# A change to a kernel

A Trainium2 kernel in Tile for eight cores. Each change is traced through the code before it is run; then its result is given, and at the end why.

## The inputs

From the reference program:

~~~python
D_MODEL = 2048
BATCH = 1
SEQ = 256
DEPTH = 1
GRID_W = 64
MEM_LEN = 256
EPS = 1e-6
NA_HEADS = 8
NA_HEAD_DIM = 128
NA_WIDTH = NA_HEADS * NA_HEAD_DIM
NA_ROWS_MAX = 8
NA_COLS = 16
MLA_HEADS = 8
MLA_Q_RANK = 512
MLA_KV_RANK = 256
MLA_NOPE_DIM = 128
MLA_ROPE_DIM = 64
MLA_V_DIM = 128
MLA_QK_DIM = MLA_NOPE_DIM + MLA_ROPE_DIM
MLA_WIDTH = MLA_HEADS * MLA_V_DIM
ROPE_THETA = 10000.0
Q_BLOCK = 128
D_MIX = NA_WIDTH + MLA_WIDTH
IN_WIDTH = 3 * NA_WIDTH + MLA_Q_RANK + MLA_KV_RANK + MLA_ROPE_DIM
X_HEADS = 4
X_HEAD_DIM = D_MODEL // X_HEADS
D_FF = ((8 * D_MODEL + 3 * 256 - 1) // (3 * 256)) * 256
kernel_name = "hybrid_natten_mla_encoder"
_drawn_inputs = setup_float32
def setup_float32(seed: int = 0) -> dict:
    key = jax.random.key(0)
    ks = jax.random.split(key, 24)
    def dense(k, shape, fan_in):
        return jax.random.normal(k, shape, jnp.float32) * (fan_in ** -0.5)
    def gain(k, shape):
        return 1.0 + 0.02 * jax.random.normal(k, shape, jnp.float32)
    L = DEPTH
    return {
        "x": jax.random.normal(ks[0], (BATCH, SEQ, D_MODEL), jnp.float32),
        "mem": jax.random.normal(ks[1], (BATCH, MEM_LEN, D_MODEL), jnp.float32),
        "ln_mix": gain(ks[2], (L, D_MODEL)),
        "w_in": dense(ks[3], (L, D_MODEL, IN_WIDTH), D_MODEL),
        "q_norm": gain(ks[4], (L, MLA_Q_RANK)),
        "kv_norm": gain(ks[5], (L, MLA_KV_RANK)),
        "w_uq": dense(ks[6], (L, MLA_Q_RANK, MLA_HEADS * MLA_QK_DIM), MLA_Q_RANK),
        "w_ukv": dense(ks[7], (L, MLA_KV_RANK, MLA_HEADS * (MLA_NOPE_DIM + MLA_V_DIM)), MLA_KV_RANK),
        "na_rpb": 0.1 * jax.random.normal(ks[8], (L, NA_HEADS, 2 * NA_ROWS_MAX - 1, 2 * NA_COLS - 1), jnp.float32),
        "na_out_norm": gain(ks[9], (L, NA_WIDTH)),
        "mla_out_norm": gain(ks[10], (L, MLA_WIDTH)),
        "w_out": dense(ks[11], (L, D_MIX, D_MODEL), D_MIX),
        "ln_mem": gain(ks[12], (L, D_MODEL)),
        "mem_norm": gain(ks[13], (L, D_MODEL)),
        "w_xq": dense(ks[14], (L, D_MODEL, D_MODEL), D_MODEL),
        "w_xk": dense(ks[15], (L, D_MODEL, D_MODEL), D_MODEL),
        "w_xv": dense(ks[16], (L, D_MODEL, D_MODEL), D_MODEL),
        "w_xo": dense(ks[17], (L, D_MODEL, D_MODEL), D_MODEL),
        "ln_ffn": gain(ks[18], (L, D_MODEL)),
        "w_gate": dense(ks[19], (L, D_MODEL, D_FF), D_MODEL),
        "w_up": dense(ks[20], (L, D_MODEL, D_FF), D_MODEL),
        "w_down": dense(ks[21], (L, D_FF, D_MODEL), D_FF),
        "final_norm": gain(ks[22], (D_MODEL,)),
    }
def setup_float32(seed=0):
    import zlib
    import numpy as np
    out = dict(_drawn_inputs(seed))
    spreads = {}
    factors = {'q_norm': 5.442,
     'kv_norm': 3.457,
     'na_out_norm': 5.333,
     'mla_out_norm': 5.487,
     'ln_mem': 8.0,
     'mem_norm': 8.0,
     'ln_ffn': 5.115,
     'final_norm': 2.828}
    for name, (base, spread) in spreads.items():
        noise = np.random.default_rng([zlib.crc32(name.encode()), seed]).standard_normal(out[name].shape)
        drawn = base * np.exp(spread * noise) if base else spread * noise
        out[name] = __import__('jax').numpy.asarray(drawn.astype(out[name].dtype))
    for name, factor in factors.items():
        out[name] = (out[name] * factor).astype(out[name].dtype)
    return out
def setup_inputs():
    return {k: jnp.asarray(v).astype(jnp.bfloat16) for k, v in setup_float32(0).items()}
~~~

## The kernel

This version passes the check below. Parts that the changes do not touch are left out, as marked.

~~~python
import numpy as np
from concourse import mybir, bass
F16 = mybir.dt.float16
F32 = mybir.dt.float32
BF = mybir.dt.bfloat16
AF = mybir.ActivationFunctionType
OP = mybir.AluOpType
AX = mybir.AxisListType
ALL = ("core_a", "core_b", "hbm")
EPS = 1e-6
def input_shard_spec():
    col = (None, None, ALL)
    return {
        "w_uq": col, "w_ukv": col, "w_out": col,
        "w_xq": col, "w_xk": col, "w_xv": col, "w_xo": col,
        "w_gate": col, "w_up": col, "w_down": (None, ALL, None),
        "na_rpb": (None, ALL, None, None),
        "na_out_norm": (None, ALL), "mla_out_norm": (None, ALL),
        "ln_mem": (None, ALL), "ln_ffn": (None, ALL),
    }
def _tables():
    i = np.arange(128)
# ... lines 23 to 25 left out
    rope = np.concatenate([np.tile(cos, (4, 1)), np.tile(np.concatenate([sin, -sin], 0), (2, 1))], 1)
# ... lines 27 to 31 left out
    R, p = i // 16, i % 16
# ... lines 33 to 36 left out
    J = np.zeros((128, 128), np.float16)
# ... lines 38 to 51 left out
def _pack(d):
    off, o = {}, 0
    for k, v in d.items():
        off[k] = (o, v.shape[1])
        o += v.shape[1]
    return np.concatenate(list(d.values()), 1), off
def kernel(tc, ins, outs):
    nc = tc.nc
    V, A, T, S, Q = nc.vector, nc.scalar, nc.tensor, nc.sync, nc.gpsimd
    rope_np, s8_np, d16 = _tables()
    b16, o16 = _pack(d16)
    t_rope = nc.inline_tensor(rope_np, name="tabrope")
    t_s8 = nc.inline_tensor(s8_np, name="tabsel8")
    t16 = nc.inline_tensor(b16, name="tab16")
    t_id = nc.inline_tensor(np.eye(128, dtype=np.float16), name="tabid")
    G = [list(range(8))]
    W = {k: v[0] for k, v in ins.items() if k != "final_norm"}
    out = outs[0][0]
    SYNC = mybir.DependencyInfo(mybir.DependencyClass.Sync, mybir.DependencyReason.DATA)
    DEPTH = 4
    ET = mybir.EngineType
    ENG = {ET.PE, ET.Activation, ET.DVE, ET.Pool, ET.SP}
    with tc.sbuf_pool(name="perm", bufs=1) as PP, tc.psum_pool(name="ps", bufs=8) as PSP:
        def psum():
            return PSP.tile([128, 512], F32, name="psb", tag="psb")
        cur = [PP]
        def sb(shape, dt, name, tag=None):
            return cur[0].tile(shape, dt, name=name, tag=tag or name)
        c_all = sb([128, 8, 2, 256], F16, "c_all")
        ssc = sb([8, 256], F32, "ssc")
        y_all = [[sb([128, 8, 128], F16, f"y_all{q}{m}") for m in range(2)] for q in range(2)]
        ssy = [[sb([8, 128], F32, f"ssy{q}{m}") for m in range(2)] for q in range(2)]
        u1_all = [sb([128, 8, 2, 128], F16, f"u1_all{q}") for q in range(2)]
        ss1 = [sb([8, 128], F32, f"ss1{q}") for q in range(2)]
        s_all = [sb([128, 256], F32, f"s_all{q}") for q in range(2)]
        o_all = [sb([128, 8, 16, 16], F16, f"o_all{q}") for q in range(2)]
# ... lines 88 to 91 left out
        f_all = [u1_all[q][:].rearrange("p a b c -> p a (b c)").bitcast(BF) for q in range(2)]
        v_all = sb([128, 8, 2, 256], F16, "v_all")
        shared = [c_all, ssc, *y_all[0], *y_all[1], *ssy[0], *ssy[1], *u1_all, *ss1, *s_all, *o_all, *ss2, *x2r, v_all]
        NS = 40
        with tc.collective(replica_groups=G, shared_outs=[t[:] for t in shared], sems=NS) as cc, tc.manual_schedule(engines=ENG):
            sems = list(cc.sems)
            def xch(dst, src, kind, pat):
                sem = sems.pop(0)
                inc = cc.remote_dma_broadcast_einops(dst, src, remote_sem=sem, **{kind: pat})
                cc.wait_inc(sem, inc, acquire=[dst])
            stream = []
            def wload(dst, src):
                d = S.dma_start(out=dst, in_=src)
                if len(stream) >= DEPTH:
                    tc.add_manual_dep(d.ins, stream[-DEPTH].ins.name, SYNC, reason="bounded DMA queue")
                stream.append(d)
            def rows(ap):
                return ap.rearrange("(k p) c -> p k c", p=128)
            def wload_k(tile, src, step):
                v = rows(src)
                n = v.shape[1]
                for k in range(0, n, step):
                    wload(tile[:, k:k + step, :], v[:, k:k + step, :])
            id16 = sb([128, 128], F16, "id16")
            id32 = sb([128, 128], F32, "id32")
            k16 = sb([128, b16.shape[1]], F16, "k16")
            k8 = sb([8, 4, 128], F32, "k8")
            sel32 = sb([128, 2, 128], F32, "sel32")
            def D(n):
                o, w = o16[n]
                return k16[:, o:o + w]
            w_out = sb([128, 16, 256], BF, "w_out")
            w_xq = sb([128, 16, 256], BF, "w_xq")
# ... lines 125 to 131 left out
            kxT = sb([128, 2, 256], F16, "kxT")
            def rsqrt(dst, src, scale=1.0):
                n = dst.shape[0]
                A.activation(dst, src, AF.Ln, bias=epst[0:n, :], scale=scale)
                A.activation(dst, dst, AF.Exp, scale=-0.5)
            def rstd_bcast(parts, sel, name):
                ps = psum()
                n = 0
                for ssd in parts:
                    w = ssd.shape[1]
                    T.matmul(ps[:, n:n + w], k8[:, sel, :], ssd, start=True, stop=True)
                    n += w
                r = sb([128, n], F32, name)
                rsqrt(r[:], ps[:, 0:n])
                return r
            def softmax_a(ps, name, scale=None):
                nm = sb([128, 1], F32, name + "nm")
                p = sb([128, 256], F16, name + "p")
                rs = sb([128, 1], F32, name + "rs")
                V.reduce_max(nm[:], ps[:, 0:256], axis=AX.X, negate=True)
                if scale is None:
                    A.activation(p[:], ps[:, 0:256], AF.Exp, bias=nm[:], accum_out=rs[:])
                else:
                    V.tensor_tensor(nm[:], nm[:], scale, op=OP.mult)
                    A.activation(p[:], ps[:, 0:256], AF.Exp, bias=nm[:], scale=scale, accum_out=rs[:])
                V.reciprocal(rs[:], rs[:])
                dg = sb([128, 128], F16, name + "dg")
                V.tensor_scalar(dg[:], id16[:], rs[:], None, op0=OP.mult)
                return p, dg, name
            def softmax_b(h):
                p, dg, name = h
                pt = psum()
                pT = sb([128, 2, 128], F16, name + "pT")
                for kt in range(2):
                    T.matmul(pt[:, kt * 128:(kt + 1) * 128], p[:, kt * 128:(kt + 1) * 128], dg[:], start=True, stop=True)
                V.tensor_copy(pT[:].rearrange("p a b -> p (a b)"), pt[:, 0:256])
                return pT
            def ssq_a(src, name):
                t = sb(list(src.shape), BF, "sq" + name)
                A.activation(t[:], src, AF.Square)
                return t
            def ssq_b(t, name, dst):
                shp = list(t.shape)
                ps = psum()
                w = shp[-1]
                if len(shp) == 3:
                    for c in range(shp[1]):
                        T.matmul(ps[0:1, 0:w], onesb[:], t[:, c, :], start=(c == 0), stop=(c == shp[1] - 1))
                else:
                    T.matmul(ps[0:1, 0:w], onesb[:], t[:], start=True, stop=True)
                r = sb([1, w], F32, "ssr" + name)
                cp = V.tensor_copy(r[:], ps[0:1, 0:w])
                xch(dst[:], r[:], "repeat", "R p t -> S (R p) t")
                return cp
            with tc.sbuf_pool(name="early", bufs=1) as EP, tc.sbuf_pool(name="early2", bufs=1) as EQ:
                cur[0] = EP
                w_c = EP.tile([128, 16, 128], BF, name="w_c")
                w_qkv = EP.tile([128, 3, 16, 128], BF, name="w_qkv")
                w_uq = EP.tile([128, 4, 192], BF, name="w_uq")
                w_ukv = EP.tile([128, 2, 256], BF, name="w_ukv")
                rope_t = EP.tile([128, 2, 256], F32, name="rope_t")
                brev = EP.tile([128, 2, 256], BF, name="brev")
                x_sb = EP.tile([128, 2, 2048], BF, name="x_sb", tag="xin")
                jk = EP.tile([128, 1024], BF, name="jk")
                grow = EP.tile([16, 128], BF, name="grow")
                grow2 = EP.tile([32, 128], BF, name="grow2")
                warm = jk
                ones32 = EP.tile([128, 128], F32, name="ones32")
                A.dma_start(out=id16[:], in_=t_id[:, :])
                S.dma_start(out=grow[:], in_=W["ln_mix"].rearrange("(k p) -> k p", p=128))
                for q in range(2):
                    for h in range(2):
                        wload(x_sb[:, q, h * 1024:(h + 1) * 1024], W["x"][q * 128:(q + 1) * 128, h * 1024:(h + 1) * 1024])
                A.preload_act_table_set("natural_log_exp_and_others")
                V.memset(warm[:, 0:512], 0.0)
                V.memset(onesb[:], 1.0)
                V.memset(epst[:], EPS)
                V.memset(grow2[:], 1.0)
                V.memset(ones32[:], 1.0)
                def warm_pe(n):
                    ps = psum()
                    for _ in range(n):
                        T.matmul(ps[:], warm[:, 0:128], warm[:, 0:512], start=True, stop=True)
# ... lines 215 to 220 left out
                    v = W[n].rearrange("(k p) -> k p", p=128)
                    Q.dma_start(out=grow2[r0:r0 + v.shape[0], :], in_=v)
                    r0 += v.shape[0]
                Q.dma_start(out=k8[:].rearrange("p a b -> p (a b)"), in_=t_s8[:, :])
                Q.dma_start(out=k16[:], in_=t16[:, :])
                for r in range(4):
                    Q.dma_start(
                        out=brev[(r % 2) * 64:(r % 2) * 64 + 64, r // 2, :].rearrange("p (a b) -> p a b", a=4),
                        in_=bass.AP(ins["na_rpb"], 31 * (7 - r) - 48, [[1, 64], [31, 4], [1, 64]]))
                spid = S.partition_id()
                coff = 3072 + (spid - spid // 7) * 128 - (spid // 6) * 64
                coff = nc.s_assert_within(coff, 3072, 3776, skip_runtime_bounds_check_because="pid is in range(8)")
                wload_k(w_c, W["w_in"][:, bass.ds(coff, 128)], 4)
                wload_k(w_qkv[:, 0], W["w_in"][:, bass.ds(spid * 128, 128)], 4)
                def gains(src, n, dst):
                    ps = psum()
                    T.matmul(ps[:, 0:n], src[:], id16[0:n, 0:n], start=True, stop=True)
                    V.tensor_copy(dst, ps[:, 0:n])
                def transp(src, q, goff, dst, acts, mid=None):
                    for kg in range(4):
                        ps = psum()
                        for k in range(4):
                            T.matmul(ps[:, k * 128:(k + 1) * 128], src[:, q, (kg * 4 + k) * 128:(kg * 4 + k + 1) * 128], id16[:], start=True, stop=True)
                        nv = 4 - acts[kg]
                        if nv:
                            V.tensor_tensor(dst[:, kg * 4:kg * 4 + nv, q * 128:(q + 1) * 128], ps[:, 0:nv * 128].rearrange("p (a b) -> p a b", a=nv),
                                            g32[:, goff + kg * 4:goff + kg * 4 + nv].unsqueeze(2).broadcast_to([128, nv, 128]), op=OP.mult)
                        if mid is not None:
                            mid(kg)
                        for k in range(nv, 4):
                            kk = kg * 4 + k
                            A.activation(dst[:, kk, q * 128:(q + 1) * 128], ps[:, k * 128:(k + 1) * 128], AF.Copy, scale=g32[:, goff + kk:goff + kk + 1])
                class Stats:
                    def __init__(self, src, name):
                        self.src, self.name = src, name
                        self.s4 = sb([128, 2, 2], F32, "s4" + name)
                        self.s2 = sb([128, 2], F32, "s2" + name)
                    def half(self, q, h):
                        A.activation(jk[:], self.src[:, q, h * 1024:(h + 1) * 1024], AF.Square, accum_out=self.s4[:, q, h:h + 1])
                    def finish(self):
                        V.tensor_tensor(self.s2[:], self.s4[:, :, 0], self.s4[:, :, 1], op=OP.add)
                        ds = EP.tile([128, 2, 128], F32, name="ds" + self.name, tag="ds")
                        for q in range(2):
                            V.tensor_scalar(ds[:, q, :], id32[:], self.s2[:, q:q + 1], None, op0=OP.mult)
                        ps = psum()
                        T.matmul(ps[:, 0:256], ones32[:], ds[:].rearrange("p a b -> p (a b)"), start=True, stop=True)
                        self.row = EP.tile([128, 256], F32, name="Rr" + self.name, tag="Rr")
                        rsqrt(self.row[:], ps[:, 0:256], 1.0 / 2048)
                        rsqrt(self.s2[:], self.s2[:], 1.0 / 2048)
                gains(grow, 16, g32[:, 0:16])
                xT = EQ.tile([128, 16, 256], F16, name="xT", tag="xT")
# ... lines 272 to 274 left out
                    if q == 0:
                        V.tensor_copy(id32[:], id16[:])
                gains(grow2, 32, g32[:, 16:48])
                stx.finish()
                gc = sb([128, 1], F32, "gc")
                vpid = V.partition_id()
                V.tensor_copy(gc[:], g32[:, bass.ds(vpid + 32, 1)])
                gna, gmla = g32[:, 40:41], g32[:, 41:42]
                psc = psum()
                for k in range(16):
                    T.matmul(psc[:, 0:256], w_c[:, k, :], xT[:, k, :], start=(k == 0), stop=(k == 15))
                c32 = sb([128, 256], F32, "c32")
                V.tensor_tensor(c32[:], psc[:, 0:256], stx.row[:], op=OP.mult)
                c_snd = sb([128, 2, 256], F16, "c_snd")
                A.activation(c_snd[:, 0, :], c32[:], AF.Copy, scale=gc[:])
# ... lines 290 to 299 left out
                for k in range(8, 16):
                    T.matmul(ps[:, 0:256], w_qkv[:, 0, k, :], xT[:, k, :], start=False, stop=(k == 15))
                V.scalar_tensor_tensor(qT[:], ps[:, 0:256], 128 ** -0.5, stx.row[:], op0=OP.mult, op1=OP.mult)
                msk = sb([128, 2, 256], BF, "msk")
                for q in range(2):
                    Q.tensor_tensor(msk[:, q, :], brev[:, q, :], D("mask"), op=OP.add)
                wload(w_uq[:], rows(W["w_uq"]))
                tc.add_manual_dep(stream[-1].ins, ssr.ins.name, SYNC, reason="send first")
                wload(w_ukv[:], rows(W["w_ukv"]))
                wload(rope_t[:].rearrange("p a b -> p (a b)"), t_rope[:, :])
                for j in (1, 2):
                    wload_k(w_qkv[:, j], W["w_in"][:, bass.ds(spid * 128 + j * 1024, 128)], 4)
                mem_sb = EP.tile([128, 2, 2048], BF, name="mem_sb", tag="xin")
                for q in range(2):
                    for h in range(2):
                        wload(mem_sb[:, q, h * 1024:(h + 1) * 1024], W["mem"][q * 128:(q + 1) * 128, h * 1024:(h + 1) * 1024])
                xo = EP.tile([128, 2, 256], BF, name="xo")
                wload(xo[:], rows(W["x"][:, bass.ds(spid * 256, 256)]))
                wload_k(w_out, W["w_out"], 4)
                w_xk = EQ.tile([128, 16, 256], BF, name="w_xk")
                wload_k(w_xk, W["w_xk"], 4)
                wload_k(w_xq, W["w_xq"], 4)
                w_xv = EQ.tile([128, 16, 256], BF, name="w_xv")
                wload_k(w_xv, W["w_xv"], 4)
                wload_k(w_xo, W["w_xo"], 4)
                for h, n in ((0, "w_gate"), (1, "w_up")):
                    wload_k(wga[:, h], W[n][:, 0:256], 4)
                def attn_out(q, m, pT, vt, g):
                    ps = psum()
                    for kt in range(2):
                        T.matmul(ps[:, 0:128], vt[:, kt, :], pT[:, kt, :], start=(kt == 0), stop=(kt == 1))
                    y = sb([128, 128], F16, f"y{q}{m}")
                    V.tensor_scalar(y[:], ps[:, 0:128], g, None, op0=OP.mult)
                    xch(y_all[q][m][:], y[:], "repeat", "R p t -> S p R t")
                    return ssq_a(ps[:, 0:128], f"y{q}{m}")
                cos, sin = rope_t[:, 0, :], rope_t[:, 1, :]
                def rope(E, src, name):
                    t = sb([128, 256], F32, name + "t")
                    u = sb([128, 256], F32, name + "u")
                    E.tensor_tensor(t[64:128, :], src[64:128, 0:256], cos[64:128, :], op=OP.mult)
                    E.tensor_tensor(u[64:96, :], src[96:128, 0:256], sin[96:128, :], op=OP.mult)
                    E.tensor_tensor(u[96:128, :], src[64:96, 0:256], sin[64:96, :], op=OP.mult)
                    E.tensor_tensor(t[64:128, :], t[64:128, :], u[64:128, :], op=OP.add)
                    return t
# ... lines 344 to 346 left out
                kr = sb([128, 2, 256], F16, "kr")
                Q.tensor_copy(kr[64:128, 0, :], krot[64:128, :])
                Q.tensor_tensor(kr[64:128, 1, :], krot[64:128, :], kr[64:128, 0, :], op=OP.subtract)
                def proj_T(w, k0, nk, c0, cn, p0=0):
                    ps = psum()
                    n = 0
                    for k in range(nk):
                        for h in range(2):
                            T.matmul(ps[p0:p0 + cn, 0:256], w[:, k, c0:c0 + cn], c_all[:, k0 + k, h, :], start=(n == 0), stop=(n == 2 * nk - 1))
                            n += 1
                    return ps
                psr = proj_T(w_uq, 0, 4, 128, 64, 64)
                Rkv = rstd_bcast([ssc[:]], 1, "Rkv")
                ps = psum()
                for kt in range(2):
                    T.matmul(ps[:, kt:kt + 1], ssc[:, kt * 128:(kt + 1) * 128], k8[:, 1, 0:1], start=True, stop=True)
                for kt in range(2):
                    T.matmul(ps[:, 2 + kt:3 + kt], ssc[:, kt * 128:(kt + 1) * 128], k8[:, 0, 0:1], start=True, stop=True)
                RC = sb([128, 4], F32, "RC")
                rsqrt(RC[:], ps[:, 0:4])
                psk = proj_T(w_ukv, 4, 2, 0, 128)
                psq = proj_T(w_uq, 0, 4, 0, 128)
                qrot = rope(V, psr, "qr")
                kn = sb([128, 2, 256], F16, "kn")
                kn32 = sb([128, 256], F32, "kn32", tag="c32")
                qr = sb([128, 2, 256], F16, "qr")
                qn = sb([128, 2, 256], F16, "qn")
                V.tensor_tensor(kn32[:], psk[:, 0:256], Rkv[:], op=OP.mult)
                V.tensor_scalar(RC[:, 2:4], RC[:, 2:4], 192 ** -0.5, None, op0=OP.mult)
                A.activation(qr[64:128, 0, :], qrot[64:128, :], AF.Copy)
                A.activation(kn[:, 0, :], kn32[:], AF.Copy)
                A.activation(qn[:, 0, :], psq[:, 0:256], AF.Copy)
# ... lines 379 to 382 left out
                vm = sb([128, 2, 128], F16, "vm")
                for kt in range(2):
                    n = 0
                    for k in range(2):
                        for h in range(2):
                            T.matmul(ps[:, kt * 128:(kt + 1) * 128], c_all[:, 4 + k, h, kt * 128:(kt + 1) * 128], w_ukv[:, k, 128:256], start=(n == 0), stop=(n == 3))
                            n += 1
                    A.activation(vm[:, kt, :], ps[:, kt * 128:(kt + 1) * 128], AF.Copy, scale=RC[:, kt:kt + 1])
                psm = []
                for q in range(2):
                    ps = psum()
# ... lines 394 to 397 left out
                    for n, (l, r) in enumerate(mm):
                        T.matmul(ps[:, 0:256], l, r, start=(n == 0), stop=(n == len(mm) - 1))
                    psm.append(ps)
                hml = [softmax_a(psm[q], f"ml{q}", RC[:, 2 + q:3 + q]) for q in range(2)]
                ps = psum()
                for k in range(16):
                    T.matmul(ps[:, 0:256], w_qkv[:, 1, k, :], xT[:, k, :], start=(k == 0), stop=(k == 15))
# ... lines 405 to 425 left out
                memT = EQ.tile([128, 16, 256], F16, name="memT", tag="xT")
                stm = Stats(mem_sb, "m")
                for q in range(2):
                    transp(mem_sb, q, 16, memT, (0, 0, 0, 4), lambda kg, q=q: stm.half(q, kg // 2) if kg % 2 == 0 else None)
                    ssq_b(sqna[q], f"y{q}0", ssy[q][0])
                stm.finish()
                pst = psum()
                for ct in range(2):
                    for q in range(2):
# ... lines 435 to 437 left out
                def bc(r):
                    return r.unsqueeze(1).broadcast_to([128, 2, 128])
                def v2(ap):
                    return ap.rearrange("p (a b) -> p a b", a=2)
                x1 = [sb([128, 2, 128], F32, f"x1{q}") for q in range(2)]
                x2 = [sb([128, 2, 128], F32, f"x2{q}") for q in range(2)]
                def send_norm(xt, goff, dst, q, nm):
                    u = sb([128, 2, 128], F16, f"u{nm}{q}")
                    V.tensor_tensor(u[:], xt[:], g32[:, goff:goff + 2].unsqueeze(2).broadcast_to([128, 2, 128]), op=OP.mult)
                    xch(dst[:], u[:], "repeat", "R p c t -> S p R c t")
                    return ssq_a(xt[:], f"{nm}{q}")
                def out_mm(q, m):
                    ps = psum()
                    for ct in range(2):
                        for r in range(8):
                            T.matmul(ps[:, ct * 128:(ct + 1) * 128], w_out[:, m * 8 + r, ct * 128:(ct + 1) * 128],
                                     y_all[q][m][:, r, :], start=(r == 0), stop=(r == 7))
                    return ps
                def xk(dt):
                    ps = psum()
                    for k in range(16):
                        T.matmul(ps[:, 0:256], w_xk[:, k, dt * 128:(dt + 1) * 128], memT[:, k, :], start=(k == 0), stop=(k == 15))
                    V.scalar_tensor_tensor(kxT[:, dt, :], ps[:, 0:256], 512 ** -0.5, stm.row[:], op0=OP.mult, op1=OP.mult)
                vx = sb([128, 2, 256], F16, "vx")
                def xv(kt):
                    ps = psum()
                    for k in range(16):
                        T.matmul(ps[:, 0:256], memT[:, k, kt * 128:(kt + 1) * 128], w_xv[:, k, :], start=(k == 0), stop=(k == 15))
                    A.activation(vx[:, kt, :], ps[:, 0:256], AF.Copy, scale=stm.s2[:, kt:kt + 1])
                t1 = []
                for q in range(2):
# ... lines 469 to 471 left out
                    V.tensor_tensor(t[:], v2(ps[:, 0:256]), bc(Ry[:]), op=OP.mult)
                    V.tensor_tensor(t[:], t[:], xTo[:, :, q * 128:(q + 1) * 128], op=OP.add)
                    t1.append(t)
                for q in range(2):
                    ps = out_mm(q, 0)
                    Ry = rstd_bcast([ssy[q][0][:]], 2, f"Rn{q}")
                    t2 = sb([128, 2, 128], F32, f"t2{q}", tag="t2")
                    V.tensor_tensor(t2[:], v2(ps[:, 0:256]), bc(Ry[:]), op=OP.mult)
                    V.tensor_tensor(x1[q][:], t1[q][:], t2[:], op=OP.add)
                    sq = send_norm(x1[q], 42, u1_all[q], q, "a")
                    xk(q)
                    ssq_b(sq, f"a{q}", ss1[q])
                def xq(q):
                    ps = psum()
                    for dt in range(2):
                        for k in range(16):
                            T.matmul(ps[:, dt * 128:(dt + 1) * 128], w_xq[:, k, dt * 128:(dt + 1) * 128], u1_all[q][:, k // 2, k % 2, :], start=(k == 0), stop=(k == 15))
                    R1 = rstd_bcast([ss1[q][:]], 3, f"R1{q}")
                    qx = sb([128, 2, 128], F16, f"qx{q}")
                    V.tensor_tensor(qx[:], v2(ps[:, 0:256]), bc(R1[:]), op=OP.mult)
                    return qx
                def scores(q, qx):
                    ps = psum()
                    for dt in range(2):
                        T.matmul(ps[:, 0:256], qx[:, dt, :], kxT[:, dt, :], start=(dt == 0), stop=(dt == 1))
                    sx = sb([128, 256], F32, f"sx{q}")
                    A.activation(sx[:], ps[:, 0:256], AF.Copy)
                    xch(s_all[q][:], sx[:], "rearrange", "R (S p) k -> S (R p) k")
                for q in range(2):
                    qx = xq(q)
                    xv(q)
                    scores(q, qx)
                xch(v_all[:], vx[:], "repeat", "R p k c -> S p R k c")
            with tc.sbuf_pool(name="late", bufs=1, reuse_waits="tile") as LP:
                wgb = LP.tile([128, 2, 16, 448], BF, name="wgb")
                w_d = LP.tile([128, 5, 2048], BF, name="w_d")
                w_d5 = LP.tile([128, 2, 512], BF, name="w_d5")
# ... lines 509 to 545 left out
                def gate_up(q):
                    R2 = []
                    def act(gp, up, np, nt, dsts):
                        gs = sb([128, 2, 128], F32, "gs")
                        ex = sb([128, 2, 128], F32, "ex")
                        us = sb([128, 2, 128], F32, "us")
                        g_, e_, u_ = gs[0:np, 0:nt, :], ex[0:np, 0:nt, :], us[0:np, 0:nt, :]
                        rb = R2[0][0:np, :].unsqueeze(1).broadcast_to([np, nt, 128])
                        rbu = rb if up[1] == 0 else R2[0][up[1]:up[1] + np, :].unsqueeze(1).broadcast_to([np, nt, 128])
                        V.tensor_tensor(g_, gp, rb, op=OP.mult)
                        A.activation(e_, g_, AF.Exp, scale=-1.0)
                        V.tensor_tensor(u_, up[0], rbu, op=OP.mult)
                        Q.tensor_tensor(u_, g_, u_, op=OP.mult)
                        A.activation(e_, e_, AF.Copy, bias=1.0)
                        V.reciprocal(e_, e_)
                        for d in dsts:
                            V.tensor_tensor(d, u_, e_, op=OP.mult)
                    def mm(ps, col, w, m0, mw, p0=0):
                        for k in range(16):
                            T.matmul(ps[p0:p0 + mw, col * 128:(col + 1) * 128], w[:, k, m0:m0 + mw], u2_all[q][:, k // 2, k % 2, :], start=(k == 0), stop=(k == 15))
                    def v3(ap):
                        return ap.rearrange("p (a b) -> p a b", b=128)
                    for gi in range(2):
                        ps = psum()
                        w, o = (wga, 0) if gi == 0 else (wgb, 0)
                        for h in range(2):
                            for m in range(2):
                                mm(ps, h * 2 + m, w[:, h], o + m * 128, 128)
                        if gi == 0:
                            R2.append(rstd_bcast([ss2[q][:]], 3, f"R2{q}"))
                        act(v3(ps[:, 0:256]), (v3(ps[:, 256:512]), 0), 128, 2, [aT[q][:, gi * 2:gi * 2 + 2, :]])
                    ps = psum()
                    for h in range(2):
                        mm(ps, h, wgb[:, h], 256, 128)
                    act(v3(ps[:, 0:128]), (v3(ps[:, 128:256]), 0), 128, 1, [aT[q][:, 4:5, :]])
                    ps = psum()
                    for k in range(16):
                        for h in range(2):
                            T.matmul(ps[64 * h:64 * h + 64, 0:128], wgb[:, h, k, 384:448], u2_all[q][:, k // 2, k % 2, :], start=(k == 0), stop=(k == 15))
                    act(v3(ps[0:64, 0:128]), (v3(ps[64:128, 0:128]), 64), 64, 1, [aT[q][0:64, 5:6, :], aT[q][64:128, 5:6, :]])
                def down(q, half):
                    pp = [psum(), psum()]
                    for i in range(2):
                        n = half * 2 + i
                        for f in range(5):
                            T.matmul(pp[i][:], aT[q][:, f, :], w_d[:, f, n * 512:(n + 1) * 512], start=(f == 0), stop=False)
                    for i in range(2):
                        T.matmul(pp[i][:], aT[q][64 * i:64 * i + 64, 5, :], w_d5[64 * i:64 * i + 64, half, :], start=False, stop=True)
                    h0 = half * 1024
                    A.activation(part[q][:, h0:h0 + 512], pp[0][:], AF.Copy)
                    V.tensor_copy(part[q][:, h0 + 512:h0 + 1024], pp[1][:])
                    xch(d_all[q][half], part[q][:, h0:h0 + 1024], "rearrange", "R (S p) n -> S (R p) n")
                def final(q):
                    ps = psum()
                    for hi in range(2):
                        for j in range(4):
                            ch = 2 * j + hi
                            T.matmul(ps[32 * j:32 * j + 32, 0:256], D(f"sel5{hi}"), d_all[q][ch // 4][:, (ch % 4) * 256:(ch % 4 + 1) * 256],
                                     start=(hi == 0), stop=(hi == 1), tile_position=(0, 32 * j))
                    x3 = sb([128, 256], F32, f"x3{q}", tag="x3")
                    V.tensor_tensor(x3[:], ps[:, 0:256], x2r[q][:], op=OP.add)
                    jk3 = sb([128, 256], BF, f"jk3{q}", tag="jk3")
                    ss3 = sb([128, 1], F32, f"ss3{q}")
                    A.activation(jk3[:], x3[:], AF.Square, accum_out=ss3[:])
                    ps = psum()
                    T.matmul(ps[:, 0:1], sel32[:, 1, :], ss3[:], start=True, stop=True)
                    rsqrt(ss3[:], ps[:, 0:1])
                    fo = sb([128, 256], BF, f"fo{q}")
                    V.scalar_tensor_tensor(fo[:], x3[:], ss3[:], gfin[:], op0=OP.mult, op1=OP.mult)
                    xch(f_all[q], fo[:], "repeat", "R p n -> S p R n")
                    ov = out[q * 128:(q + 1) * 128, :].rearrange("(r p) (j n) -> j p r n", r=8, j=8)
                    for j in range(8):
                        (S if j % 2 else A).dma_start(out=ov[j], in_=f_all[q][16 * j:16 * j + 16, :, :])
                gate_up(0)
                for q in range(2):
                    ps = psum()
# ... lines 622 to 627 left out
                down(0, 0)
                down(0, 1)
                down(1, 0)
                final(0)
                down(1, 1)
                final(1)
~~~

## The check

Each version is built for the chip and then run in the instruction-level simulator with its race detector on. The run must end, and the outputs must be finite and agree with the reference within bounds. A version can fail by a data race, a semaphore race, a deadlock, NaN or inf, wrong values, a read of memory that it has not written, or a refusal by the build. The simulator fills memory that was never written with NaN and refuses most reads of bytes that still belong to an earlier tile. Tile gives a tile its slot at its first write; tiles of one tag take their slots in the order in which the code first writes them, while other ready work may be reordered; a deadlock over slots is found when the kernel is built.

## Change 1, to the kernel above

~~~diff
--- before.py
+++ after.py
@@ -192,16 +192,18 @@
                 rope_t = EP.tile([128, 2, 256], F32, name="rope_t")
                 brev = EP.tile([128, 2, 256], BF, name="brev")
                 x_sb = EP.tile([128, 2, 2048], BF, name="x_sb", tag="xin")
-                jk = EP.tile([128, 1024], BF, name="jk")
+                jk = o_all[0][:].rearrange("p a b c -> p (a b c)").bitcast(BF)[:, 0:1024]
                 grow = EP.tile([16, 128], BF, name="grow")
                 grow2 = EP.tile([32, 128], BF, name="grow2")
-                warm = jk
+                jk2 = o_all[1][:].rearrange("p a b c -> p (a b c)").bitcast(BF)[:, 0:1024]
+                warm = jk2
                 ones32 = EP.tile([128, 128], F32, name="ones32")
                 A.dma_start(out=id16[:], in_=t_id[:, :])
-                S.dma_start(out=grow[:], in_=W["ln_mix"].rearrange("(k p) -> k p", p=128))
                 for q in range(2):
                     for h in range(2):
                         wload(x_sb[:, q, h * 1024:(h + 1) * 1024], W["x"][q * 128:(q + 1) * 128, h * 1024:(h + 1) * 1024])
+                        if q + h == 0:
+                            S.dma_start(out=grow[:], in_=W["ln_mix"].rearrange("(k p) -> k p", p=128))
                 A.preload_act_table_set("natural_log_exp_and_others")
                 V.memset(warm[:, 0:512], 0.0)
                 V.memset(onesb[:], 1.0)
@@ -221,17 +223,14 @@
                     v = W[n].rearrange("(k p) -> k p", p=128)
                     Q.dma_start(out=grow2[r0:r0 + v.shape[0], :], in_=v)
                     r0 += v.shape[0]
-                Q.dma_start(out=k8[:].rearrange("p a b -> p (a b)"), in_=t_s8[:, :])
-                Q.dma_start(out=k16[:], in_=t16[:, :])
-                for r in range(4):
-                    Q.dma_start(
-                        out=brev[(r % 2) * 64:(r % 2) * 64 + 64, r // 2, :].rearrange("p (a b) -> p a b", a=4),
-                        in_=bass.AP(ins["na_rpb"], 31 * (7 - r) - 48, [[1, 64], [31, 4], [1, 64]]))
                 spid = S.partition_id()
                 coff = 3072 + (spid - spid // 7) * 128 - (spid // 6) * 64
                 coff = nc.s_assert_within(coff, 3072, 3776, skip_runtime_bounds_check_because="pid is in range(8)")
                 wload_k(w_c, W["w_in"][:, bass.ds(coff, 128)], 4)
+                S.dma_start(out=k8[:].rearrange("p a b -> p (a b)"), in_=t_s8[:, :])
                 wload_k(w_qkv[:, 0], W["w_in"][:, bass.ds(spid * 128, 128)], 4)
+                wload(w_uq[:], rows(W["w_uq"]))
+                wload(w_ukv[:], rows(W["w_ukv"]))
                 def gains(src, n, dst):
                     ps = psum()
                     T.matmul(ps[:, 0:n], src[:], id16[0:n, 0:n], start=True, stop=True)
@@ -255,15 +254,20 @@
                         self.src, self.name = src, name
                         self.s4 = sb([128, 2, 2], F32, "s4" + name)
                         self.s2 = sb([128, 2], F32, "s2" + name)
-                    def half(self, q, h):
-                        A.activation(jk[:], self.src[:, q, h * 1024:(h + 1) * 1024], AF.Square, accum_out=self.s4[:, q, h:h + 1])
+                    def half(self, q, h, dve=False):
+                        v = self.src[:, q, h * 1024:(h + 1) * 1024]
+                        if dve:
+                            V.scalar_tensor_tensor(jk2, v, 1.0, v, op0=OP.mult, op1=OP.mult, accum_out=self.s4[:, q, h:h + 1])
+                        else:
+                            A.activation(jk, v, AF.Square, accum_out=self.s4[:, q, h:h + 1])
+                    def sums(self):
+                        V.tensor_tensor(self.s2[:], self.s4[:, :, 0], self.s4[:, :, 1], op=OP.add)
+                        self.ds = EP.tile([128, 2, 128], F32, name="ds" + self.name, tag="ds")
+                        for q in range(2):
+                            V.tensor_scalar(self.ds[:, q, :], id32[:], self.s2[:, q:q + 1], None, op0=OP.mult)
                     def finish(self):
-                        V.tensor_tensor(self.s2[:], self.s4[:, :, 0], self.s4[:, :, 1], op=OP.add)
-                        ds = EP.tile([128, 2, 128], F32, name="ds" + self.name, tag="ds")
-                        for q in range(2):
-                            V.tensor_scalar(ds[:, q, :], id32[:], self.s2[:, q:q + 1], None, op0=OP.mult)
                         ps = psum()
-                        T.matmul(ps[:, 0:256], ones32[:], ds[:].rearrange("p a b -> p (a b)"), start=True, stop=True)
+                        T.matmul(ps[:, 0:256], ones32[:], self.ds[:].rearrange("p a b -> p (a b)"), start=True, stop=True)
                         self.row = EP.tile([128, 256], F32, name="Rr" + self.name, tag="Rr")
                         rsqrt(self.row[:], ps[:, 0:256], 1.0 / 2048)
                         rsqrt(self.s2[:], self.s2[:], 1.0 / 2048)
@@ -275,14 +279,17 @@
                     if q == 0:
                         V.tensor_copy(id32[:], id16[:])
                 gains(grow2, 32, g32[:, 16:48])
-                stx.finish()
+                stx.sums()
                 gc = sb([128, 1], F32, "gc")
                 vpid = V.partition_id()
                 V.tensor_copy(gc[:], g32[:, bass.ds(vpid + 32, 1)])
                 gna, gmla = g32[:, 40:41], g32[:, 41:42]
+                warm_pe(5)
                 psc = psum()
                 for k in range(16):
                     T.matmul(psc[:, 0:256], w_c[:, k, :], xT[:, k, :], start=(k == 0), stop=(k == 15))
+                    if k == 11:
+                        stx.finish()
                 c32 = sb([128, 256], F32, "c32")
                 V.tensor_tensor(c32[:], psc[:, 0:256], stx.row[:], op=OP.mult)
                 c_snd = sb([128, 2, 256], F16, "c_snd")
@@ -300,15 +307,16 @@
                 for k in range(8, 16):
                     T.matmul(ps[:, 0:256], w_qkv[:, 0, k, :], xT[:, k, :], start=False, stop=(k == 15))
                 V.scalar_tensor_tensor(qT[:], ps[:, 0:256], 128 ** -0.5, stx.row[:], op0=OP.mult, op1=OP.mult)
-                msk = sb([128, 2, 256], BF, "msk")
-                for q in range(2):
-                    Q.tensor_tensor(msk[:, q, :], brev[:, q, :], D("mask"), op=OP.add)
-                wload(w_uq[:], rows(W["w_uq"]))
+                wload(rope_t[:].rearrange("p a b -> p (a b)"), t_rope[:, :])
                 tc.add_manual_dep(stream[-1].ins, ssr.ins.name, SYNC, reason="send first")
-                wload(w_ukv[:], rows(W["w_ukv"]))
-                wload(rope_t[:].rearrange("p a b -> p (a b)"), t_rope[:, :])
                 for j in (1, 2):
                     wload_k(w_qkv[:, j], W["w_in"][:, bass.ds(spid * 128 + j * 1024, 128)], 4)
+                    if j == 1:
+                        S.dma_start(out=k16[:], in_=t16[:, :])
+                        for r in range(4):
+                            S.dma_start(
+                                out=brev[(r % 2) * 64:(r % 2) * 64 + 64, r // 2, :].rearrange("p (a b) -> p a b", a=4),
+                                in_=bass.AP(ins["na_rpb"], 31 * (7 - r) - 48, [[1, 64], [31, 4], [1, 64]]))
                 mem_sb = EP.tile([128, 2, 2048], BF, name="mem_sb", tag="xin")
                 for q in range(2):
                     for h in range(2):
@@ -318,9 +326,9 @@
                 wload_k(w_out, W["w_out"], 4)
                 w_xk = EQ.tile([128, 16, 256], BF, name="w_xk")
                 wload_k(w_xk, W["w_xk"], 4)
-                wload_k(w_xq, W["w_xq"], 4)
                 w_xv = EQ.tile([128, 16, 256], BF, name="w_xv")
                 wload_k(w_xv, W["w_xv"], 4)
+                wload_k(w_xq, W["w_xq"], 4)
                 wload_k(w_xo, W["w_xo"], 4)
                 for h, n in ((0, "w_gate"), (1, "w_up")):
                     wload_k(wga[:, h], W[n][:, 0:256], 4)
@@ -347,6 +355,9 @@
                 kr = sb([128, 2, 256], F16, "kr")
                 Q.tensor_copy(kr[64:128, 0, :], krot[64:128, :])
                 Q.tensor_tensor(kr[64:128, 1, :], krot[64:128, :], kr[64:128, 0, :], op=OP.subtract)
+                msk = sb([128, 2, 256], BF, "msk")
+                for q in range(2):
+                    Q.tensor_tensor(msk[:, q, :], brev[:, q, :], D("mask"), op=OP.add)
                 def proj_T(w, k0, nk, c0, cn, p0=0):
                     ps = psum()
                     n = 0
@@ -359,11 +370,9 @@
                 Rkv = rstd_bcast([ssc[:]], 1, "Rkv")
                 ps = psum()
                 for kt in range(2):
-                    T.matmul(ps[:, kt:kt + 1], ssc[:, kt * 128:(kt + 1) * 128], k8[:, 1, 0:1], start=True, stop=True)
-                for kt in range(2):
-                    T.matmul(ps[:, 2 + kt:3 + kt], ssc[:, kt * 128:(kt + 1) * 128], k8[:, 0, 0:1], start=True, stop=True)
-                RC = sb([128, 4], F32, "RC")
-                rsqrt(RC[:], ps[:, 0:4])
+                    T.matmul(ps[:, 2 * kt:2 * kt + 2], ssc[:, kt * 128:(kt + 1) * 128], k8[:, 0:2, 0], start=True, stop=True)
+                RC = sb([128, 2, 2], F32, "RC")
+                rsqrt(RC[:].rearrange("p a b -> p (a b)"), ps[:, 0:4])
                 psk = proj_T(w_ukv, 4, 2, 0, 128)
                 psq = proj_T(w_uq, 0, 4, 0, 128)
                 qrot = rope(V, psr, "qr")
@@ -372,7 +381,7 @@
                 qr = sb([128, 2, 256], F16, "qr")
                 qn = sb([128, 2, 256], F16, "qn")
                 V.tensor_tensor(kn32[:], psk[:, 0:256], Rkv[:], op=OP.mult)
-                V.tensor_scalar(RC[:, 2:4], RC[:, 2:4], 192 ** -0.5, None, op0=OP.mult)
+                V.tensor_scalar(RC[:, :, 0], RC[:, :, 0], 192 ** -0.5, None, op0=OP.mult)
                 A.activation(qr[64:128, 0, :], qrot[64:128, :], AF.Copy)
                 A.activation(kn[:, 0, :], kn32[:], AF.Copy)
                 A.activation(qn[:, 0, :], psq[:, 0:256], AF.Copy)
@@ -387,7 +396,7 @@
                         for h in range(2):
                             T.matmul(ps[:, kt * 128:(kt + 1) * 128], c_all[:, 4 + k, h, kt * 128:(kt + 1) * 128], w_ukv[:, k, 128:256], start=(n == 0), stop=(n == 3))
                             n += 1
-                    A.activation(vm[:, kt, :], ps[:, kt * 128:(kt + 1) * 128], AF.Copy, scale=RC[:, kt:kt + 1])
+                    A.activation(vm[:, kt, :], ps[:, kt * 128:(kt + 1) * 128], AF.Copy, scale=RC[:, kt, 1:2])
                 psm = []
                 for q in range(2):
                     ps = psum()
@@ -398,7 +407,7 @@
                     for n, (l, r) in enumerate(mm):
                         T.matmul(ps[:, 0:256], l, r, start=(n == 0), stop=(n == len(mm) - 1))
                     psm.append(ps)
-                hml = [softmax_a(psm[q], f"ml{q}", RC[:, 2 + q:3 + q]) for q in range(2)]
+                hml = [softmax_a(psm[q], f"ml{q}", RC[:, q, 0:1]) for q in range(2)]
                 ps = psum()
                 for k in range(16):
                     T.matmul(ps[:, 0:256], w_qkv[:, 1, k, :], xT[:, k, :], start=(k == 0), stop=(k == 15))
@@ -426,9 +435,12 @@
                 memT = EQ.tile([128, 16, 256], F16, name="memT", tag="xT")
                 stm = Stats(mem_sb, "m")
                 for q in range(2):
-                    transp(mem_sb, q, 16, memT, (0, 0, 0, 4), lambda kg, q=q: stm.half(q, kg // 2) if kg % 2 == 0 else None)
+                    transp(mem_sb, q, 16, memT, (0, 0, 2, 4))
                     ssq_b(sqna[q], f"y{q}0", ssy[q][0])
-                stm.finish()
+                for q in range(2):
+                    stm.half(q, 0)
+                    stm.half(q, 1, True)
+                stm.sums()
                 pst = psum()
                 for ct in range(2):
                     for q in range(2):
@@ -472,15 +484,22 @@
                     V.tensor_tensor(t[:], v2(ps[:, 0:256]), bc(Ry[:]), op=OP.mult)
                     V.tensor_tensor(t[:], t[:], xTo[:, :, q * 128:(q + 1) * 128], op=OP.add)
                     t1.append(t)
+                stm.finish()
+                sqa = []
                 for q in range(2):
                     ps = out_mm(q, 0)
                     Ry = rstd_bcast([ssy[q][0][:]], 2, f"Rn{q}")
                     t2 = sb([128, 2, 128], F32, f"t2{q}", tag="t2")
                     V.tensor_tensor(t2[:], v2(ps[:, 0:256]), bc(Ry[:]), op=OP.mult)
                     V.tensor_tensor(x1[q][:], t1[q][:], t2[:], op=OP.add)
-                    sq = send_norm(x1[q], 42, u1_all[q], q, "a")
-                    xk(q)
-                    ssq_b(sq, f"a{q}", ss1[q])
+                    sqa.append(send_norm(x1[q], 42, u1_all[q], q, "a"))
+                    if q == 1:
+                        xk(0)
+                    ssq_b(sqa[q], f"a{q}", ss1[q])
+                xk(1)
+                for q in range(2):
+                    xv(q)
+                xch(v_all[:], vx[:], "repeat", "R p k c -> S p R k c")
                 def xq(q):
                     ps = psum()
                     for dt in range(2):
@@ -499,9 +518,7 @@
                     xch(s_all[q][:], sx[:], "rearrange", "R (S p) k -> S (R p) k")
                 for q in range(2):
                     qx = xq(q)
-                    xv(q)
                     scores(q, qx)
-                xch(v_all[:], vx[:], "repeat", "R p k c -> S p R k c")
             with tc.sbuf_pool(name="late", bufs=1, reuse_waits="tile") as LP:
                 wgb = LP.tile([128, 2, 16, 448], BF, name="wgb")
                 w_d = LP.tile([128, 5, 2048], BF, name="w_d")
@@ -583,19 +600,30 @@
                         for h in range(2):
                             T.matmul(ps[64 * h:64 * h + 64, 0:128], wgb[:, h, k, 384:448], u2_all[q][:, k // 2, k % 2, :], start=(k == 0), stop=(k == 15))
                     act(v3(ps[0:64, 0:128]), (v3(ps[64:128, 0:128]), 64), 64, 1, [aT[q][0:64, 5:6, :], aT[q][64:128, 5:6, :]])
-                def down(q, half):
+                def down(q, half, mid=None):
                     pp = [psum(), psum()]
+                    last = q == 1 and half == 1
+                    h0 = half * 1024
                     for i in range(2):
                         n = half * 2 + i
                         for f in range(5):
                             T.matmul(pp[i][:], aT[q][:, f, :], w_d[:, f, n * 512:(n + 1) * 512], start=(f == 0), stop=False)
-                    for i in range(2):
-                        T.matmul(pp[i][:], aT[q][64 * i:64 * i + 64, 5, :], w_d5[64 * i:64 * i + 64, half, :], start=False, stop=True)
-                    h0 = half * 1024
-                    A.activation(part[q][:, h0:h0 + 512], pp[0][:], AF.Copy)
-                    V.tensor_copy(part[q][:, h0 + 512:h0 + 1024], pp[1][:])
+                        if last:
+                            T.matmul(pp[i][:], aT[q][64 * i:64 * i + 64, 5, :], w_d5[64 * i:64 * i + 64, half, :], start=False, stop=True)
+                            if i == 0:
+                                A.activation(part[q][:, h0:h0 + 512], pp[0][:], AF.Copy)
+                                if mid is not None:
+                                    mid()
+                    if last:
+                        V.tensor_copy(part[q][:, h0 + 512:h0 + 768], pp[1][:, 0:256])
+                        A.activation(part[q][:, h0 + 768:h0 + 1024], pp[1][:, 256:512], AF.Copy)
+                    else:
+                        for i in range(2):
+                            T.matmul(pp[i][:], aT[q][64 * i:64 * i + 64, 5, :], w_d5[64 * i:64 * i + 64, half, :], start=False, stop=True)
+                        A.activation(part[q][:, h0:h0 + 512], pp[0][:], AF.Copy)
+                        V.tensor_copy(part[q][:, h0 + 512:h0 + 1024], pp[1][:])
                     xch(d_all[q][half], part[q][:, h0:h0 + 1024], "rearrange", "R (S p) n -> S (R p) n")
-                def final(q):
+                def final_a(q):
                     ps = psum()
                     for hi in range(2):
                         for j in range(4):
@@ -606,7 +634,10 @@
                     V.tensor_tensor(x3[:], ps[:, 0:256], x2r[q][:], op=OP.add)
                     jk3 = sb([128, 256], BF, f"jk3{q}", tag="jk3")
                     ss3 = sb([128, 1], F32, f"ss3{q}")
-                    A.activation(jk3[:], x3[:], AF.Square, accum_out=ss3[:])
+                    V.scalar_tensor_tensor(jk3[:], x3[:], 1.0, x3[:], op0=OP.mult, op1=OP.mult, accum_out=ss3[:])
+                    return x3, ss3
+                def final_b(q, h):
+                    x3, ss3 = h
                     ps = psum()
                     T.matmul(ps[:, 0:1], sel32[:, 1, :], ss3[:], start=True, stop=True)
                     rsqrt(ss3[:], ps[:, 0:1])
@@ -615,7 +646,7 @@
                     xch(f_all[q], fo[:], "repeat", "R p n -> S p R n")
                     ov = out[q * 128:(q + 1) * 128, :].rearrange("(r p) (j n) -> j p r n", r=8, j=8)
                     for j in range(8):
-                        (S if j % 2 else A).dma_start(out=ov[j], in_=f_all[q][16 * j:16 * j + 16, :, :])
+                        (A if q == 1 and j % 2 else S).dma_start(out=ov[j], in_=f_all[q][16 * j:16 * j + 16, :, :])
                 gate_up(0)
                 for q in range(2):
                     ps = psum()
@@ -628,6 +659,7 @@
                 down(0, 0)
                 down(0, 1)
                 down(1, 0)
-                final(0)
-                down(1, 1)
-                final(1)
+                h0 = final_a(0)
+                down(1, 1, lambda: final_b(0, h0))
+                h1 = final_a(1)
+                final_b(1, h1)
~~~

### Trace

1. The hunks, in order.
 - `jk` and `warm` become views of `o_all[0]` and `o_all[1]`, and `jk` leaves EP.
 - `grow` is loaded after the first x piece.
 - The k8, k16 and brev loads move from Q to S. w_uq and w_ukv load early, and rope_t takes the `ssr` dependency.
 - `Stats` splits into `sums` and `finish`, and `half` gains a DVE form.
 - `warm_pe(5)` is added, and `stx.finish()` moves inside the psc loop at k == 11.
 - `msk` moves behind `kr`; w_xv loads before w_xq.
 - `RC` becomes [128,2,2].
 - The memory transposes use `(0, 0, 2, 4)`; statistics follow them; `stm.finish()` comes after t1.
 - xk, xv and the v_all exchange are reordered.
 - `down` gets `mid` and a `last` branch; `final` splits in two; output DMA queues change.

2. Shape of the views. `o_all[q]` is [128,8,16,16] F16, 2048 elements per partition. Bitcast to BF it stays 2048, and `[:, 0:1024]` is in range. `warm[:, 0:512]` lies inside `jk2` and is memset before any warm matmul. `scalar_tensor_tensor` overwrites `jk2` only in the memory statistics, after the printed warm-up calls.

3. Could a remote write of o arrive while `jk` or `jk2` is still being written? The o exchange itself is in unprinted lines, but o is the cross-attention output and needs `s_all`.
 - On core A the last scratch writes are the four `stm.half` calls: ACT on h=0, DVE on h=1, for q=0 and 1.
 - The same instructions write `s4[:, q, h]`. `sums` reads all four, `ds` follows, then the `finish` matmul and `stm.row`.
 - `xk` multiplies by `stm.row`, `scores` reads `kxT`, and `sx` is sent by `"R (S p) k -> S (R p) k"`, so every core waits for A's rows.
 - A core with a complete `s_all` therefore comes after A's scratch writes. PE reads of `warm` precede the score matmuls on A's PE, whose matmuls complete in program order.
 - The chain passes through waited semaphores, so no race here.

4. Does the DVE square sum correctly? `in0` and `in1` are both `v`, in SBUF and in one quadrant, so the two-input quadrant hazard in the Trainium skill's VectorE page does not arise. The accumulator goes to F32 `s4`. That `accum_out` of `scalar_tensor_tensor` adds, rather than reducing with op1, is not settled by the printed lines, and the Trainium skill does not say. This stays a residual risk, used in two places.

5. S loads. Is every byte written before its first read?
 - `grow` precedes `gains(grow, ...)`. k8 precedes `rstd_bcast`. k16 and brev are issued after the j=1 weights and precede the moved `msk`, their first printed reader.
 - Lines between the old and new k16 loads are partly unprinted, so an early reader there cannot be excluded outright.
 - A cast needs SWDGE, as the DMA page says. brev is BF from bf16 input. k16 is F16 from the packed table. k8 is F32, and the dtype of `s8_np` sits in the omitted part of `_tables`; it is not judged.
 - brev bounds: the largest start is r=0, 169, and the last element is 169+63+93+63 = 388, below one head's 15·31 = 465.

6. Could S block for ever on `ssr`? `rope_t` waits for it. `ssr` comes from the c projection, needing x, w_c, grow, grow2 and id16, all issued earlier or on A and Q. Nothing behind rope_t on S feeds it. Q now waits at `msk` for brev and k16, whose S predecessors depend only on `ssr` and the bounded stream. No cycle.

7. Split statistics. Tags `ds` and `Rr` have one slot each.
 - `stx.ds` is read by the matmul at k=11, and `stm.sums` writes later.
 - `stm.row` is first written after t1, when c32, qT and the remaining stx uses are already ahead in program order.
 - psc keeps its own bank while `finish` starts a group in another slot; `start` clears only its own bank. k=12..15 go on accumulating. c32 comes after finish.
 - `xk` and `xv` are called only after `stm.finish()`. Closed.

8. RC. For kt=0 the output is columns 0:2, for kt=1 columns 2:4. `k8[:, 0:2, 0]` gives sel 0 then sel 1. So `RC[:, kt, 0]` is the former `RC[:, 2+kt]` and `RC[:, kt, 1]` the former `RC[:, kt]`. The 192 scale strikes index 0, softmax takes `RC[:, q, 0:1]`, and vm takes `1:2`. The second start clears bits in the bank but leaves the first columns' finished data. Values agree.

9. Transposes: for kg=2, acts 2 gives nv=2, so DVE writes k=0,1 and ACT writes k=2,3; kg=3 is all ACT; kg=0,1 all DVE. All 16 slices are covered. ACT and DVE share a bank, and Tile serialises a same-bank pair.

10. v_all is sent earlier, before xq. `vx` is complete after `xv(0)` and `xv(1)`. v_all is its own shared tensor. The semaphore is popped in the same order on every core, so exchanges pair up. In the loop, q=0 sends u1, q=1 sends and then runs `xk(0)`, then `xk(1)`; both halves of `kxT` exist before `scores`. w_xv ahead of w_xq matches the new use.

11. Tail. In `down(1, 1)`, first writes to psb go pp[0], the final_b bank, pp[1]; few of the eight slots are live.
 - pp[0] closes with rows 0:64, is copied, and `mid` runs. pp[1] closes with rows 64:128 in a different bank.
 - Copies cover 512+256+256 = 1024 columns before the exchange.
 - `h0` inside `down` is local; the lambda takes the kernel's `h0`, the pair from `final_a(0)`.
 - Tag x3: `x3` for q=1 is first written in `final_a(1)`, after `final_b(0)` read the old one. jk3 is alike.
 - S waits for f_all[0] of all cores; each sends it before its own wait, so cores do not block each other. All q=0 outputs go on S and q=1 alternates; all eight j are covered.
 - f_all[0] overwrites u1_all[0], whose readers finished before the d exchange that `final_a(0)` needs.

12. Weighing. No printed line yields a certain fault. The riskiest new access is the scratch in `o_all` against remote writes, and `V.scalar_tensor_tensor(kxT...stm.row)` together with the all-to-all `s_all` exchange closes it. What remains is the accumulator meaning in step 4, a possible unseen k16 reader and the k8 table dtype. The forecast is a pass.

Verdict before the run: it passes the check (chance of passing: 80 in 100).

### Result

The version passed the check.

## Why change 1 passed

A near version failed with a data race:

~~~text
concourse.bass_interp.WorkerRaceCondition: Worker process crashed during simulation: 1 (exit code 1), 2 (exit code 1), 3 (exit code 1), 4 (exit code 1), 5 (exit code 1), 6 (exit code 1), 7 (exit code 1), 8 (exit code 1)
Worker 1 raised bass_rust.RaceCondition: Multi-core race on v_all_122: prior op issued by core 0, current op issued by core 1 (detected on core 0)
WRITE(v_all_122) without proper synchronization with prior op WRITE(v_all_122) which is core 0 Activation instruction #48, but this WRITE is only synchronized with core 0 Activation instructions through #34.
[cut]
~~~

From that version to this one:

~~~diff
--- before.py
+++ after.py
@@ -193,8 +193,8 @@
                 brev = EP.tile([128, 2, 256], BF, name="brev")
                 x_sb = EP.tile([128, 2, 2048], BF, name="x_sb", tag="xin")
-                jk = v_all[:].rearrange("p a b c -> p (a b c)").bitcast(BF)[:, 0:1024]
+                jk = o_all[0][:].rearrange("p a b c -> p (a b c)").bitcast(BF)[:, 0:1024]
                 grow = EP.tile([16, 128], BF, name="grow")
                 grow2 = EP.tile([32, 128], BF, name="grow2")
-                jk2 = v_all[:].rearrange("p a b c -> p (a b c)").bitcast(BF)[:, 1024:2048]
+                jk2 = o_all[1][:].rearrange("p a b c -> p (a b c)").bitcast(BF)[:, 0:1024]
                 warm = jk2
                 ones32 = EP.tile([128, 128], F32, name="ones32")
~~~

The riskiest edit puts scratch for `warm`, the squares and the warm-up matmuls into buffers that peers write remotely. The rule, shown by the near version's message, is that a peer's write into a core's shared buffer must be ordered after that core's own prior writes of the same bytes.

With both scratch views in `v_all`, core 1's WRITE of `v_all_122` on core 0 was ordered only after core 0 Activation instructions through #34, while core 0's prior WRITE was Activation #48. That is likely `A.activation(jk, v, AF.Square, ...)`, the only printed Activation write into that view. `xch(v_all[:], vx[:], ...)` now runs straight after `xv(1)`, before `scores`. A `repeat` send is a push, and its data need only the sender's own memory rows, weights and statistics; what it has received by then does not reach as far as core 0's squares.

Here the views are `jk = o_all[0]...` and `jk2 = o_all[1]...`. The o exchange is in unprinted lines, but its values need softmaxed scores, hence `s_all`. Core 0's contribution to `s_all` passes through `kxT`, which is multiplied by `stm.row`, which derives from `s4`, written by those same scratch instructions. The declared wait holds no engine by itself, but `acquire=[dst]` makes each later reader of `s_all` wait for the rows of every core. So a peer that sends o follows every core's last scratch write.

On a chip. No chip run of this version is shown, and a pass in the simulator leaves that open.

The trace in hindsight. The forecast was right. Step 3 decided it: it followed the scratch writes through `s4`, `stm.row`, `kxT` and the `s_all` exchange.

In step 5 `msk` is indeed the first printed reader of k16, since `final_a` reads `D(...)` only later.

Step 3 leaned on the unprinted o exchange, step 5 on the unprinted k16 readers and k8 dtype. Step 4 left the accumulator meaning open; the pass settles it for the simulator, along with the k16 and k8 doubts. Step 10 checked the earlier `v_all` send without noting why scratch there would have raced.

To carry over. When local scratch is aliased onto a buffer that peers write remotely, check that each sender's data depends on something every receiver sent after its last scratch access, and recheck when that send moves earlier.
